# A change to a kernel

A Trainium2 kernel in raw Bass. Each change is traced through the code before it is run; then its result is given, and at the end why.

## The inputs

From the reference program:

~~~python
D_MODEL = 1024
BATCH = 1
SEQ = 256
DEPTH = 2
N_MIXERS = 2
N_CONV = (DEPTH + 1) // 2
N_ATTN = DEPTH // 2
CONV_WIDTH = 31
N_HEADS = 8
HEAD_DIM = D_MODEL // (2 * N_HEADS)
V_DIM = 2 * HEAD_DIM
Q_BLOCK = 128
NUM_BUCKETS = 32
MAX_EXACT = NUM_BUCKETS // 2
MAX_DISTANCE = 128
D_FF = int(math.ceil(8 * D_MODEL / 3 / 256) * 256)
PLE_DIM = 256
EPS = 1e-6
DEPTH_2 = 1
CHUNK = 64
SGU_BLOCK = 128
D_A = 1024
A_GROUPS = 8
A_GROUP_DIM = D_A // A_GROUPS
D_B = 1024
POOL_WINDOWS = (2, 4, 8, 16)
B_GROUPS = len(POOL_WINDOWS)
B_GROUP_DIM = D_B // B_GROUPS
D_C = 1024
CONV_WIDTH_2 = 3
N_BRANCH = 3
SPLIT_SIZES = (D_A, D_A, D_A, D_B, D_B, D_C, D_C, D_C, D_C, N_BRANCH * D_MODEL)
N_IN = sum(SPLIT_SIZES)
SPLIT_OFFSETS = tuple(int(o) for o in np.cumsum(SPLIT_SIZES)[:-1])
RMS_EPS = 1e-6
LN_EPS = 1e-5
_drawn_inputs = setup_inputs
def setup_inputs(seed=0):
    out = dict(first_inputs(seed))
    for name, value in second_inputs(seed + 1).items():
        if name != "x":
            out[name + "_2"] = value
    return out
def setup_inputs(seed=0):
    import zlib
    import numpy as np
    out = dict(_drawn_inputs(seed))
    spreads = {}
    factors = {'conv_b_pw1': 3.064,
     'conv_ln_b': 3.394,
     'attn_q_norm_g': 2.681,
     'attn_k_norm_g': 2.743,
     'attn_lambda_k2': 4.135,
     'ple_norm_g': 5.14,
     'sgu_ln_g_2': 8.0,
     'sgu_ln_b_2': 48.807,
     'sgu_b_2': 8.0,
     'pool_b_2': 8.0,
     'pool_scale_2': 3.62,
     'conv_b_2': 50.073,
     'attn_lambda_k1': 2.856}
    for name, (base, spread) in spreads.items():
        noise = np.random.default_rng([zlib.crc32(name.encode()), seed]).standard_normal(out[name].shape)
        drawn = base * np.exp(spread * noise) if base else spread * noise
        out[name] = __import__('jax').numpy.asarray(drawn.astype(out[name].dtype))
    for name, factor in factors.items():
        out[name] = (out[name] * factor).astype(out[name].dtype)
    return out
~~~

## The kernel

This version passes the check below. Parts that the changes do not touch are left out, as marked.

~~~python
import math
from contextlib import ExitStack
import numpy as np
import concourse.bass as bass
from concourse import mybir
F32 = mybir.dt.float32
F32R = mybir.dt.float32r
I32 = mybir.dt.int32
ALU = mybir.AluOpType
ACT = mybir.ActivationFunctionType
AX = mybir.AxisListType.X
P = 128
SEQ, D = 256, 1024
# ... lines 14 to 19 left out
HD = 64
# ... lines 21 to 26 left out
HALF = 2048
RAW, SPLIT = 4, 3
# ... lines 29 to 36 left out
G, NPIECE = {}, 0
for _name, _n in STREAM:
    G[_name] = NPIECE
    NPIECE += _n
# ... lines 41 to 44 left out
PCOL, PCOLS = {}, 0
# ... lines 46 to 58 left out
def build(nc, ws, x_tok, p_feat, par, rows, lam_rows, rel, onehot, sgu_w, pool_m, toep, u_scr, out):
    ctx = ExitStack()
    with ctx:
# ... lines 62 to 65 left out
        raw = sb("raw", [P, RAW, HALF])
        w_hi = sb("w_hi", [P, SPLIT, HALF], F32R)
        w_lo = sb("w_lo", [P, SPLIT, HALF], F32R)
# ... lines 69 to 73 left out
        prm = sb("prm", [P, PCOLS])
# ... lines 75 to 78 left out
        p_t1 = sb("p_t1", [P, 2, SEQ])
        lam_t = sb("lam_t", [P, 4, HD])
# ... lines 81 to 108 left out
        p_t0 = view(9456, 2, SEQ)
# ... lines 110 to 161 left out
        raw_loaded = [sem(f"raw_loaded{s}") for s in range(RAW)]
        hi_done, lo_done, w_used = sem("hi_done"), sem("lo_done"), sem("w_used")
# ... lines 164 to 167 left out
        def S(name):
            if name not in ev:
                ev[name] = sem(name)
            return ev[name]
        def lo_ready(eng, g):
            if g == 0:
                eng.wait_ge(S("first_lo_b"), 1)
            elif g in POOL_LO:
                eng.wait_ge(S("lo_pool"), POOL_LO.index(g) + 1)
            else:
                eng.wait_ge(lo_done, g - len([p for p in POOL_LO if p < g]))
        def staged(key):
            return stage_x[:, job_no[key], :] if key[0] == "x" else stage[:, job_no[key] % 2, :]
        def col(name, i=0, n=1):
            return prm[:, PCOL[name] + i:PCOL[name] + i + n]
        filled = {}
        jobs = {}
        job_no = {}
        block = ctx.enter_context(nc.Block())
        @block.sync
# ... lines 188 to 194 stand in the diff
                    sp.wait_ge(S("ld_u0"), 128)
                sp.dma_start(raw[:, g % RAW, :], ws[g]).then_inc(raw_loaded[g % RAW], 16)
            for n_ in range(2):
                sp.wait_ge(S("out_ready_0"), n_ + 1)
                sp.dma_start(out[0:P, n_ * 512:(n_ + 1) * 512], av[:, 0, n_ * 512:(n_ + 1) * 512]).then_inc(S("stored"), 16)
            sp.wait_ge(S("out_left"), 1)
            sp.dma_start(out[P:2 * P, 0:512], av[:, 1, 0:512]).then_inc(S("stored"), 16)
            sp.wait_ge(S("stored"), 64)
        def bcast(src, i, n=1):
            return bass.AP(src.tensor, i * D, [[0, P], [D, n], [1, D]]) if n > 1 else \
                bass.AP(src.tensor, i * D, [[0, P], [1, D]])
        @block.tensor
        def _(pe):
            released = [None] * 8
            frees = [0] * 8
            count = {"filled": 0, "gain": 0}
            def begin(b):
                if released[b]:
                    pe.wait_ge(*released[b])
            def end(key, b, ins, piece=None, release=None):
# ... lines 215 to 234 left out
            def token_chunk(key, g0, a_hi, a_lo, ready=None, between=None, release=None, hooks={}, at=0):
                for a in range(2):
                    lo_ready(pe, g0 + a)
                    s = (g0 + a) % SPLIT
                    for t in range(TT):
# ... lines 240 to 244 left out
                        for k in range(4):
                            c = slice(k * 512, (k + 1) * 512)
                            ins = mm3(banks[b][:, :], tok(a_hi, 4 * a + k, t), tok(a_lo, 4 * a + k, t),
                                      w_hi[:, s, c], w_lo[:, s, c], a == 0 and k == 0, a == 1 and k == 3)
# ... lines 249 to 252 left out
                        for step in hooks.get((a, t), ()):
                            step()
# ... lines 255 to 281 left out
            def projection_part(layer, g, b, t, n):
                begin(b)
                for k in range(2):
                    c = slice(k * D + n * 512, k * D + (n + 1) * 512)
                    ins = mm3(banks[b][:, :], tok(z_hi, KB - 2 + k, t), tok(z_lo, KB - 2 + k, t),
                              w_hi[:, g % SPLIT, c], w_lo[:, g % SPLIT, c], k == 0, k == 1)
# ... lines 288 to 296 left out
            def feature_piece(key, g, b, release=None, ready=None):
                lo_ready(pe, g)
                begin(b)
                for c in range(2):
                    for k in range(KB):
# ... lines 302 to 304 left out
                        ins = mm3(banks[b][:, c * SEQ:(c + 1) * SEQ], w_hi[:, g % SPLIT, w], w_lo[:, g % SPLIT, w],
# ... lines 306 to 311 left out
            def ffn(layer, m):
# ... lines 313 to 324 left out
                def down(q):
                    for a in range(2 if q < 5 else 1):
# ... lines 327 to 330 left out
                        for n in range(2):
                            for t in range(TT):
# ... lines 333 to 335 left out
                                for k in range(2):
                                    c = slice(k * D + n * 512, k * D + (n + 1) * 512)
                                    zk = (2 * i + k) % KB
                                    ins = mm3(banks[b][:, :], tok(z_hi, zk, t), tok(z_lo, zk, t),
                                              w_hi[:, g % SPLIT, c], w_lo[:, g % SPLIT, c],
# ... lines 341 to 348 left out
                        if q == 4 and a == 0:
                            hidden_job(GU - 1)
                for i in range(GU):
                    token_chunk(("gu", layer, i), g0 + gu_at(i), x_hi, x_lo, ready=ready_from(m) if i == 0 else None,
                                release=lambda t: (S("hidden"), 2 * (GU * layer + i) + t + 1),
                                between=(lambda: hidden_job(i - 1)) if i else None,
                                hooks=later(m, 1) if i == 0 else {})
                    if i >= 2 and i % 2 == 0:
                        down(i // 2 - 1)
                down(5)
            def ple(layer, m):
                g0 = G[f"ple{layer}"]
                token_chunk(("ple", layer, 0), g0, x_hi, x_lo, ready=ready_from(m), hooks=later(m, 1))
                token_chunk(("ple", layer, 1), g0 + 2, x_hi, x_lo, between=lambda: h_jobs(m + 1, 0))
            def keep_warm(times, b):
                begin(b)
                for _ in range(times):
                    pe.transpose(banks[b][:, 0:P], ident[:, :], ident[:, :])
            def keep_busy(times, b):
                begin(b)
# ... lines 369 to 375 stand in the diff
            pe.wait_ge(S("ld_bias"), 32)
            begin(4)
            end("bias", 4, pe.matmul(banks[4][0:HEADS, 0:384], rel_t[:, :], onehot_t[:, :], start=True, stop=True))
            keep_busy(5, 7)
            def first_piece():
                b = (0, 5)
                for n in range(2):
                    wait_job(("x", n, 0), ("x", n, 1))
                    pe.wait_ge(S(("first_lo_a", "first_lo_b")[n]), 1)
                    for c in range(2):
                        if n == 0:
                            begin(b[c])
                        for k in range(4 * n, 4 * n + 4):
                            w = slice(k * 256 + c * P, k * 256 + (c + 1) * P)
                            ins = mm3(banks[b[c]][:, 0:SEQ], w_hi[:, 0, w], w_lo[:, 0, w], x_hi[:, k, :], x_lo[:, k, :],
                                      k == 0, k == KB - 1)
                end(("pw1", 0), 0, ins, 0, (S("u"), 1))
                released[5] = (S("u"), 1)
            def pw1(f):
                q = PW_AT[f]
# ... lines 396 to 462 left out
            def by_feature(key, g0, release):
                for a in range(2):
                    lo_ready(pe, g0 + a)
                    s = (g0 + a) % SPLIT
                    for k in range(4):
                        z_ready(4 * a + k)
                        for t in range(TT):
# ... lines 470 to 472 left out
                            ins = mm3(banks[t][:, :], tok(z_hi, 4 * a + k, t), tok(z_lo, 4 * a + k, t),
                                      w_hi[:, s, c], w_lo[:, s, c], a == 0 and k == 0, a == 1 and k == 3)
# ... lines 475 to 483 left out
            def logits(hd):
                def go():
                    j, b0 = hd % 4, 4 + 2 * (hd % 2)
                    for c in range(2):
                        begin(b0 + c)
                        r = slice(c * HD, (c + 1) * HD)
                        pe.matmul(banks[b0 + c][:, 0:SEQ], q_f[r, j, P:SEQ], k_f[r, j, :], start=True, stop=True)
                        ins = pe.matmul(banks[b0 + c][:, SEQ:384], q_f[r, j, 0:P], k_f[r, j, 0:P], start=True, stop=True)
                        end(("lg", hd, c), b0 + c, ins, release=(S("lg_read"), 2 * hd + c + 1))
                return go
            def group_logits(hd):
                def go():
                    hg = hd // 4
                    wait_job(("qk", hg, 0, 0), ("qk", hg, 0, 1), ("qk", hg, 1, 0), ("qk", hg, 1, 1))
                    logits(hd)()
                return go
            def weights(hd):
                def go():
                    pe.wait_ge(S("w_mix"), hd + 1)
                    n = job_no[("w", hd)] = len(job_no)
                    b = 2 + n % 2
                    begin(b)
                    for k in range(3):
                        ins = pe.transpose(banks[b][:, k * P:(k + 1) * P], wt[:, hd % 2, k * P:(k + 1) * P], ident[:, :])
                    end(("tr", "w", hd), b, ins, release=(S("w_copied"), hd + 1))
                return go
            def values(pair):
                def go():
# ... lines 512 to 520 stand in the diff
                        pe.matmul(t1, w[:, P:2 * P], vv[:, 1, d], start=False, stop=True)
                        ins = pe.matmul(t0, w[:, 2 * P:3 * P], vv[:, 0, d], start=True, stop=True)
                    end(("pv", pair), b, ins)
                return go
            def qk_jobs(hg, i):
                def go():
                    for t in range(TT):
                        transpose_job(("qk", hg, i, t), qk_t[:, i, t, :], (S("qk_normed"), 4 * hg + 2 * i + t + 1), False)
                return go
            g = G["qkv"]
            token_chunk(("q", 0), g, x_hi, x_lo, ready=ready_from(2), hooks=later(2, 1))
            token_chunk(("k", 0), g + 2, x_hi, x_lo)
            token_chunk(("q", 1), g + 4, x_hi, x_lo,
                        hooks={(0, 1): [qk_jobs(0, 0)], (1, 0): [qk_jobs(0, 1)], (1, 1): [group_logits(0), logits(1)]})
            token_chunk(("k", 1), g + 6, x_hi, x_lo,
                        hooks={(0, 0): [logits(2)], (0, 1): [weights(0)], (1, 0): [logits(3)]})
            token_chunk(("v", 0), g + 8, x_hi, x_lo, release=lambda t: (S("v_copied"), t + 1),
                        hooks={(0, 0): [weights(1)], (0, 1): [qk_jobs(1, 0)], (1, 0): [weights(2)]})
# ... lines 539 to 545 stand in the diff
                    transpose_job(("o", n, t), oo[:, t, n * 512:(n + 1) * 512], (S("o_normed"), 2 * n + t + 1), False)
            projection(1, G["proj1"], (4, 5, 6, 7), between=lambda: o_jobs(0))
            def o_ready(a, t):
                wait_job(("o", a, t))
            token_chunk(("wo", 0), G["wo"], z_hi, z_lo, ready=o_ready, hooks={(0, 0): [lambda: o_jobs(1)]}, release=h_release(3, 0))
            token_chunk(("wo", 1), G["wo"] + 2, z_hi, z_lo, between=lambda: h_jobs(3, 0), release=h_release(3, 1))
            ffn(1, 3)
            ple(1, 4)
            for name in ("av", "au"):
                for n in range(2):
                    token_chunk((name, n), G[name] + 2 * n, x_hi, x_lo,
                                ready=ready_from(5) if name == "av" and n == 0 else None,
                                hooks=later(5, 1) if name == "av" and n == 0 else {})
            begin(4)
            pe.wait_ge(S("diag"), 2)
            for t in range(TT):
                ins = pe.matmul(banks[4][:, t * P:(t + 1) * P], ones[:, :], diag[:, t, :], start=True, stop=True)
            end("r_row", 4, ins)
            token_chunk(("az", 0), G["az"], x_hi, x_lo)
            pe.wait_ge(S("sgu_masked"), 1)
# ... lines 566 to 613 left out
            for n in range(2):
                for t in range(TT):
                    b = 4 * n + t
                    begin(b)
                    for w in (2 * n, 2 * n + 1):
                        for k in range(2):
                            c = slice((2 * w + k) * 256, (2 * w + k + 1) * 256)
                            ins = mm3(banks[b][:, (w % 2) * 256:(w % 2 + 1) * 256], tok(z_hi, 2 * w + k, t),
                                      tok(z_lo, 2 * w + k, t), w_hi[:, g % SPLIT, c], w_lo[:, g % SPLIT, c],
# ... lines 623 to 643 left out
        def take(eng, key):
            s, v, b, _ = filled[key]
            eng.wait_ge(s, v)
            return banks[b], bank_free[b]
        def freed(eng, key):
            eng.wait_ge(*filled[key][3])
        @block.gpsimd
        def _(pool):
            n = [0]
            def link(ins):
                n[0] += 1
                ins.then_inc(pool_step, 1)
                pool.wait_ge(pool_step, n[0])
            link(pool.memset(ident[:, :], 0.0))
            pool.affine_select(out=ident[:, :], in_=ident[:, :], compare_op=ALU.not_equal, fill=1.0, base=0,
                               pattern=[[-1, P]], channel_multiplier=1).then_inc(S("consts"), 1)
            pool.memset(ones[:, :], 1.0).then_inc(S("consts"), 1)
            pool.memset(inv_d, 1.0 / D).then_inc(S("consts"), 1)
            pool.memset(u_pad[:, :, TAPS - 1 + SEQ:PADDED], 0.0)
            pool.memset(u_pad[:, :, 0:TAPS - 1], 0.0).then_inc(S("consts"), 1)
# ... lines 664 to 670 stand in the diff
            def build_taps(i):
                at = PCOL["dw_q"] + ROUNDS * QUADS * i
                pool.tensor_tensor(taps_of[:, i, :, :, :].rearrange("p q j c -> p (q j) c"),
                                   lanes.unsqueeze(1).to_broadcast([P, ROUNDS * QUADS, LANE]),
                                   prm[:, at:at + ROUNDS * QUADS].unsqueeze(2).to_broadcast([P, ROUNDS * QUADS, LANE]),
                                   ALU.mult).then_inc(S("taps_built"), 1)
            def low(g):
                pool.wait_ge(hi_done, g + 1)
                pool.tensor_tensor(w_lo[:, g % SPLIT, :], raw[:, g % RAW, :], w_hi[:, g % SPLIT, :].bitcast(F32),
# ... lines 680 to 689 stand in the diff
            low(4)
            build_taps(0)
            low(5)
            build_taps(1)
            pool.wait_ge(S("p_hi"), 1)
            pool.tensor_tensor(z_lo[:, KB - 2:KB, :], p_t0, z_hi[:, KB - 2:KB, :].bitcast(F32), ALU.subtract) \
                .then_inc(S("p_split"), 1)
            pool.dma_start(row_b2, bcast(rows, 0)).then_inc(S("ld_b2"), 16)
            low(6)
            build_taps(2)
            low(7)
            build_taps(3)
            low(8)
            pool.wait_ge(S("conv"), 2)
            link(pool.tensor_tensor(y_part, y[:, 0, :], y[:, 1, :], ALU.add))
            pool.wait_ge(S("conv_pe"), 1)
            link(pool.tensor_tensor(y_part, y_part, y[:, 4, :], ALU.add))
            low(9)
            pool.wait_ge(S("conv"), 3)
            pool.tensor_tensor(y_part, y_part, y[:, 2, :], ALU.add).then_inc(S("y_part"), 1)
# ... lines 710 to 725 left out
            pool.dma_start(toep_t[:, :, 0:SEQ], bass.AP(toep.tensor, P - 1, [[383, P], [P * 384, HEADS], [1, SEQ]])) \
                .then_inc(S("ld_toep"), 16)
            pool.dma_start(toep_t[:, :, SEQ:384], bass.AP(toep.tensor, 2 * P - 1, [[383, P], [P * 384, HEADS], [1, P]])) \
# ... lines 729 to 739 left out
            for n_ in range(4):
                pool.wait_ge(S("qk_ss"), 2 * n_ + 2)
                c = slice(16 + 16 * (n_ % 2), 32 + 16 * (n_ % 2))
                link(pool.tensor_scalar(qk_v, st[:, c], 1.0 / HD, EPS, ALU.mult, ALU.add))
# ... lines 744 to 757 left out
            pool.wait_ge(S("lo_pool"), len(POOL_LO))
            pool.wait_ge(S("r_done"), 6)
            pool.memset(sgu_t[HD:P, :, 0:HD], 0.0).then_inc(S("sgu_masked"), 1)
            pool.wait_ge(S("h_done"), 24)
            pool.dma_start(pm, pool_m).then_inc(S("ld_pm"), 16)
            pool.wait_ge(S("sgu_ready"), 2)
            pool.dma_start(pool_row, bcast(rows, 3, 2)).then_inc(S("ld_pool"), 16)
            for t in range(TT):
                for q in range(2):
                    freed(pool, ("mixed", t, q))
            pool.dma_start(final_row, bcast(rows, 5)).then_inc(S("ld_final"), 16)
            for t in range(TT):
                pool.wait_ge(S("h_ss"), 25 + t)
                link(pool.tensor_scalar(st2[:, 58 + t:59 + t], st[:, t:t + 1], D * EPS, None, ALU.add))
            for t in range(TT):
                pool.wait_ge(S("h_ss"), 27 + t)
                link(pool.tensor_tensor(st[:, 8 + t:9 + t], st2[:, 58 + t:59 + t], st[:, 2 + t:3 + t], ALU.add))
                pool.tensor_tensor(st2[:, 12 + t:13 + t], st[:, 8 + t:9 + t], st2[:, 56:57], ALU.pow).then_inc(S("out_r"), 1)
        @block.scalar
        def _(act):
            fed = [0]
            def feed(to):
                while fed[0] <= min(to, NPIECE - 1):
                    g = fed[0]
                    act.wait_ge(raw_loaded[g % RAW], 16 * (g // RAW + 1))
                    if g >= SPLIT:
                        act.wait_ge(w_used, g - SPLIT + 1)
                    act.activation(w_hi[:, g % SPLIT, :], raw[:, g % RAW, :], ACT.Copy).then_inc(hi_done, 1)
                    fed[0] += 1
            def ahead(g):
                feed(g + SPLIT - 1)
            tables = [0]
            def table(func):
                c = 10 + tables[0]
                tables[0] += 1
                act.activation(st[:, c:c + 1], ident[:, 0:1], func)
            def split_hi(key, dst, k0, w):
                freed(act, ("tr",) + key)
                src = staged(key).rearrange("p (k c) -> p k c", k=4)
                act.activation(dst[:, k0:k0 + 4, w], src, ACT.Copy).then_inc(S("t_hi"), 1)
            def h_split(m, n):
                for t in range(TT):
                    split_hi((m, n, t), x_hi, 4 * n, slice(t * P, (t + 1) * P))
            def scaled_hi(m, n, t, gname):
                bank, _ = take(act, ("tr", m, n, t))
                for k in range(4):
                    ins = act.activation(x_hi[:, 4 * n + k, t * P:(t + 1) * P], bank[:, k * P:(k + 1) * P], ACT.Copy,
                                         scale=col(gname, 4 * n + k))
# ... lines 806 to 816 left out
            def plain_hi(key, dst, k0, w):
                bank, _ = take(act, ("tr",) + key)
                src = bank[:, :].rearrange("p (k c) -> p k c", k=4)
                act.activation(dst[:, k0:k0 + 4, w], src, ACT.Copy).then_inc(S("t_hi"), 1)
            def ffn(layer, m, gname):
                g0 = G[f"ffn{layer}"]
                def hidden_hi(i):
                    bank, _ = take(act, ("tr", "hid", layer, i))
                    k0 = (2 * i) % KB
                    act.activation(z_hi[:, k0:k0 + 2, :], bank[:, :].rearrange("p (k s) -> p k s", k=2),
                                   ACT.Copy).then_inc(S("t_hi"), 1)
# ... lines 828 to 857 left out
            def ple(layer, m):
                g0 = G[f"ple{layer}"]
                for n in range(2):
                    ahead(g0 + 2 * n)
                    if n:
                        h_split(m + 1, 0)
                        h_stats(m + 1, 0)
                    ahead(g0 + 2 * n + 1)
                    for t in range(TT):
                        bank, free = take(act, (("ple", layer, n), t))
                        if n == 0 and t == 0:
                            act.wait_ge(S("r_done"), m + 1)
                        if n:
                            act.wait_ge(S("gate_used"), 4 * layer + t + 1)
                        act.activation(gate_t[:, t, :], bank[:, :], ACT.Sigmoid,
                                       scale=st2[:, 2 * m + t:2 * m + t + 1]).then_inc(free, 1)
                h_stats(m + 1, 1)
                split_hi((m + 1, 1, 0), x_hi, 4, slice(0, P))
                feed(g0 + 6)
                split_hi((m + 1, 1, 1), x_hi, 4, slice(P, 2 * P))
            def p_split(layer):
                act.wait_ge(S(f"ld_p{layer}"), 16)
                act.activation(z_hi[:, KB - 2:KB, :], p_t1[:, :, :] if layer else p_t0, ACT.Copy).then_inc(S("p_hi"), 1)
            def proj_copy(layer):
                for t in range(TT):
# ... lines 883 to 889 stand in the diff
                act.wait_ge(S(f"ld_h{t}"), 16)
                act.activation(sq_x[:, t, :], h[:, t, :], ACT.Square, accum_out=st[:, 80 + t:81 + t]) \
                   .then_inc(S("x_ss"), 1)
# ... lines 893 to 908 stand in the diff
                if q >= 2:
                    act.wait_ge(S("u"), q - 1)
                src = bank[:, SEQ:2 * SEQ] if q else banks[5][:, 0:SEQ]
                act.activation(sig[:, q % 2, :], src, ACT.Sigmoid, bias=col("b_g", f)).then_inc(S("sig"), 1)
            def conv_out(f):
                bank, _ = take(act, ("conv", f))
                act.activation(y[:, f, :], bank[:, 0:SEQ], ACT.Identity, bias=col("dw_b", f)).then_inc(S("conv_pe"), 1)
            act.wait_ge(S("consts"), 4)
            def store(f):
                act.wait_ge(S("u"), PW_AT[f] + 1)
                act.dma_start(u_scr[f - CONV_PE], u_pad[:, slot[f], :]).then_inc(S("u_out"), 16)
            def spread(f):
                i = f - CONV_PE
                act.wait_ge(S("u_out"), 16 * (i + 1))
                if i >= 3:
                    take(act, ("conv", f - 3))
                for t0 in range(4):
                    act.dma_start(u_rows[i % 3][t0 * LANE:(t0 + 1) * LANE, :, :],
                                  bass.AP(u_scr.tensor, i * P * PADDED + t0, [[PADDED, LANE], [LANE * PADDED, QUADS], [1, SPREAD]])) \
                       .then_inc(S(f"ld_u{i % 3}"), 16)
# ... lines 929 to 961 left out
            for t, n_ in ((0, 0), (0, 1)):
                bank, free = take(act, ("proj", 0, t, n_))
                act.activation(pp[:, t, n_ * 512:(n_ + 1) * 512], bank[:, :], ACT.Copy).then_inc(free, 1)
            for i, (f0, f1) in enumerate(BLOCKS):
# ... lines 966 to 972 left out
                act.activation(z_hi[:, f0:f1, :], v_f[:, f0:f1, :], ACT.Copy).then_inc(S("v_hi"), 1)
            feed(G["pw2"] + 2)
            for t, n_ in ((1, 0), (1, 1)):
                bank, free = take(act, ("proj", 0, t, n_))
                act.activation(pp[:, t, n_ * 512:(n_ + 1) * 512], bank[:, :], ACT.Copy).then_inc(free, 1)
            ahead(G["pw2"] + 2)
            ahead(G["pw2"] + 3)
            h_split(0, 0)
            h_stats(0, 0)
            h_stats(0, 1)
            h_split(0, 1)
# ... lines 984 to 992 left out
            def qk_evac(hg, i, between=None):
                for t in range(TT):
# ... lines 995 to 999 left out
                    act.activation(qk_t[:, i, t, :], bank[:, :], ACT.Copy, scale=st2[:, 4 + t:5 + t]).then_inc(free, 1)
# ... lines 1001 to 1005 left out
            def qk_features(hg, i):
                for t in range(TT):
# ... lines 1008 to 1010 left out
                    act.activation((q_f, k_f)[i][:, :, t * P:(t + 1) * P],
                                   bank[:, :].rearrange("p (j s) -> p j s", j=4), ACT.Copy,
                                   scale=st[:, 92 + i:93 + i]).then_inc(free, 1)
            def exps(hd):
                act.wait_ge(S("lg_read"), 2 * hd + 2)
                v, c0 = lg[hd % 2], 4 * (hd % 2)
# ... lines 1017 to 1020 left out
            def weights(hd):
                bank, free = take(act, ("tr", "w", hd))
                act.activation(w_f[hd], bank[:, 0:384], ACT.Copy).then_inc(S("w_copied"), 1)
            def v_evac(hg, t):
                bank, free = take(act, (("v", hg), t))
                act.activation(vv[:, t, hg * 512:(hg + 1) * 512], bank[:, :], ACT.Copy, scale=st2[:, 4 + t:5 + t]) \
                   .then_inc(S("v_copied"), 1)
            def o_squares(pair):
                freed(act, ("pv", pair))
                for j in range(4):
                    t, hd, n_ = j // 2, 2 * pair + j % 2, 4 * pair + j
                    if n_ >= 2:
                        act.wait_ge(S("o_ss"), n_ - 1)
                    act.activation(sq_o[:, j % 2, :], oo[:, t, hd * P:(hd + 1) * P], ACT.Square,
                                   accum_out=st[:, 48 + 8 * (hd // 4) + 4 * t + hd % 4:
                                                49 + 8 * (hd // 4) + 4 * t + hd % 4]).then_inc(S("o_ss"), 1)
            def o_hi(n):
                for t in range(TT):
                    bank, _ = take(act, ("tr", "o", n, t))
                    act.activation(z_hi[:, 4 * n:4 * n + 4, t * P:(t + 1) * P], bank[:, :].rearrange("p (k c) -> p k c", k=4),
                                   ACT.Copy, scale=st[:, 95:96]).then_inc(S("t_hi"), 1)
# ... lines 1042 to 1052 left out
            weights(0)
# ... lines 1054 to 1056 left out
            weights(1)
# ... lines 1058 to 1062 left out
            weights(2)
# ... lines 1064 to 1067 left out
            weights(3)
# ... lines 1069 to 1071 left out
            weights(4)
            v_evac(1, 1)
            exps(7)
            weights(5)
            weights(6)
            o_squares(0)
            weights(7)
# ... lines 1079 to 1088 left out
            h_split(3, 0)
# ... lines 1090 to 1092 left out
            h_split(3, 1)
# ... lines 1094 to 1128 left out
            evac("bp", ACT.Copy, av, extra=lambda n, t: freed(act, ("mixed", 1, 1)))
            for n in range(2):
                if n:
                    for w in range(4):
                        bank, _ = take(act, ("pool", w))
                        act.activation(z_hi[:, 2 * w:2 * w + 2, :], bank[:, :].rearrange("p (k s) -> p k s", k=2),
                                       ACT.Copy).then_inc(S("t_hi"), 1)
# ... lines 1136 to 1158 left out
            for j in range(KB):
# ... lines 1160 to 1165 left out
                act.activation(c_h[:, s, :], bank[:, 0:SEQ], ACT.Copy).then_inc(S("c_hc"), 1)
# ... lines 1167 to 1170 left out
                act.activation(z_hi[:, j, :], c_f[:, s, :], ACT.Copy).then_inc(S("yc_hi"), 1)
# ... lines 1172 to 1184 left out
            ahead(NPIECE)
            h_stats(6, 0)
            def out_half(t, n_):
# ... lines 1188 to 1190 left out
                act.activation(av[:, t, c], av[:, t, c], ACT.Copy, scale=st2[:, 12 + t:13 + t]).then_inc(S(f"out_ready_{t}"), 1)
# ... lines 1192 to 1199 left out
        def _(dve):
            fed = [0]
# ... lines 1202 to 1206 left out
            def feed(to):
                while fed[0] <= min(to, NPIECE - 1):
                    g = fed[0]
                    fed[0] += 1
                    if g in POOL_LO:
                        continue
                    dve.wait_ge(hi_done, g + 1)
                    dve.tensor_tensor(w_lo[:, g % SPLIT, :], raw[:, g % RAW, :], w_hi[:, g % SPLIT, :].bitcast(F32),
                                      ALU.subtract).then_inc(lo_done, 1)
            def ahead(g):
                feed(g + SPLIT - 1)
            def rsqrt(src, v, yy, tmp, scale, eps, done, fill={}):
# ... lines 1219 to 1228 left out
                for j, step in enumerate(steps):
                    for i in range(len(src)):
                        if j:
                            dve.wait_ge(dve_step, at[i])
                        ins = step(i)
# ... lines 1234 to 1254 left out
            def split_lo(key, hi, lo, k0, w):
# ... lines 1256 to 1260 left out
                dve.tensor_tensor(lo[:, k0:k0 + 4, w], staged(key).rearrange("p (k c) -> p k c", k=4),
                                  hi[:, k0:k0 + 4, w].bitcast(F32), ALU.subtract).then_inc(S("x_split"), 1)
            def scaled_lo(m, n, t, gname):
# ... lines 1264 to 1267 left out
                for k in range(4):
                    w = slice(t * P, (t + 1) * P)
                    ins = dve.scalar_tensor_tensor(out=x_lo[:, 4 * n + k, w], in0=bank[:, k * P:(k + 1) * P],
                                                   scalar=col(gname, 4 * n + k), in1=x_hi[:, 4 * n + k, w].bitcast(F32),
                                                   op0=ALU.mult, op1=ALU.subtract)
                ins.then_inc(S("x_split"), 1)
            def h_split(m, n, gname):
                for t in range(TT):
                    gain_block((m, n, t), col(gname, 4 * n, 4))
                    if n and m in BY_TILE:
                        split_lo((m, n, t), x_hi, x_lo, 4 * n, slice(t * P, (t + 1) * P))
                for t in range(0 if n and m in BY_TILE else TT):
                    split_lo((m, n, t), x_hi, x_lo, 4 * n, slice(t * P, (t + 1) * P))
            def plain_lo(key, hi, lo, k0, w):
# ... lines 1282 to 1284 left out
                dve.tensor_tensor(lo[:, k0:k0 + 4, w], bank[:, :].rearrange("p (k c) -> p k c", k=4),
                                  hi[:, k0:k0 + 4, w].bitcast(F32), ALU.subtract).then_inc(free, 1)
            def ffn(layer, m, gname):
                g0 = G[f"ffn{layer}"]
                def hidden_lo(i):
# ... lines 1290 to 1293 left out
                    dve.tensor_tensor(z_lo[:, k0:k0 + 2, :], bank[:, :].rearrange("p (k s) -> p k s", k=2),
                                      z_hi[:, k0:k0 + 2, :].bitcast(F32), ALU.subtract).then_inc(free, 1)
# ... lines 1296 to 1328 left out
            def ple(layer, m, gname):
                g0 = G[f"ple{layer}"]
                for n in range(2):
                    ahead(g0 + 2 * n)
                    if n:
                        h_split(m + 1, 0, gname)
                    ahead(g0 + 2 * n + 1)
                    for t in range(TT):
                        freed(dve, (("ple", layer, n), t))
                        c = slice(n * 512, (n + 1) * 512)
                        dve.tensor_tensor(prod_t[:, t, :], gate_t[:, t, :], pp[:, t, c], ALU.mult).then_inc(S("gate_used"), 1)
                        dve.wait_ge(S("gate_used"), 4 * layer + 2 * n + t + 1)
                        dve.tensor_tensor(h[:, t, c], h[:, t, c], prod_t[:, t, :], ALU.add).then_inc(S("h_done"), 1)
                h_split(m + 1, 1, gname)
                feed(g0 + 6)
            def p_split(layer):
                dve.wait_ge(S("p_hi"), layer + 1)
                dve.tensor_tensor(z_lo[:, KB - 2:KB, :], p_t1[:, :, :] if layer else p_t0, z_hi[:, KB - 2:KB, :].bitcast(F32),
                                  ALU.subtract).then_inc(S("p_split"), 1)
            dve.wait_ge(S("consts"), 1)
            dve.tensor_reduce(lanes, ident[:, :].rearrange("p (s c) -> p c s", s=QUADS), AX, ALU.add).then_inc(S("lanes"), 1)
            dve.wait_ge(S("ld_par"), 16)
            dve.wait_ge(S("x_ss"), 2)
            dve.wait_ge(S("x_r"), 1)
# ... lines 1353 to 1361 stand in the diff
            for t in range(TT):
                gain_block(("x", 1, t), col("conv_g", 4, 4))
            for t in range(TT):
                split_lo(("x", 1, t), x_hi, x_lo, 4, slice(t * P, (t + 1) * P))
            feed(2)
            dve.wait_ge(S("consts"), 4)
            def gated(f):
                q = PW_AT[f]
                bank, free = take(dve, ("pw1", f))
                dve.wait_ge(S("sig"), q + 1)
                if f == CONV_PE + 3:
                    dve.wait_ge(S("u_out"), 16)
                dve.scalar_tensor_tensor(out=u_pad[:, slot[f], TAPS - 1:TAPS - 1 + SEQ], in0=bank[:, 0:SEQ], scalar=col("b_a", f),
                                         in1=sig[:, q % 2, :], op0=ALU.add, op1=ALU.mult).then_inc(S("u"), 1)
            def taps_on_vector(f, side):
                last = [0, 0]
                dve.wait_ge(S("u"), PW_AT[f] + 1)
                if f:
                    dve.wait_ge(S("conv"), f)
                sums = (banks[6][:, 0:SEQ], banks[6][:, SEQ:2 * SEQ])
# ... lines 1382 to 1411 left out
            for i in range(4):
                k = slice(2 * i, 2 * i + 2)
                dve.tensor_tensor(y[:, k, :], y[:, k, :], bank[:, 0:SEQ].unsqueeze(1).to_broadcast([P, 2, SEQ]),
                                  ALU.subtract).then_inc(S("centred"), 1)
# ... lines 1416 to 1431 left out
            def v_split(i):
# ... lines 1433 to 1435 left out
                dve.tensor_tensor(z_lo[:, k, :], v_f[:, k, :], z_hi[:, k, :].bitcast(F32), ALU.subtract) \
# ... lines 1437 to 1450 left out
            h_split(0, 0, "ffn_g0")
# ... lines 1452 to 1455 left out
            h_split(0, 1, "ffn_g0")
            ffn(0, 0, "ple_g0")
            dve.wait_ge(S("ld_lam"), 16)
            link(dve.tensor_tensor(lam_t[:, 0:4:2, :], lam_t[:, 0:4:2, :], lam_t[:, 1:4:2, :], ALU.mult))
            dve.tensor_reduce(st[:, 88:90], lam_t[:, 0:4:2, :], AX, ALU.add).then_inc(S("lam_sum"), 1)
            dve.tensor_scalar(st[:, 92:93], col("q_g"), HD ** -0.5, None, ALU.mult).then_inc(S("attn_small"), 1)
# ... lines 1462 to 1466 left out
            link(dve.tensor_tensor(st[:, 94:95], st[:, 91:92], st[:, 90:91], ALU.subtract))
# ... lines 1468 to 1470 left out
            def qk_sums(hg, i):
                for t in range(TT):
                    dve.wait_ge(S("qk_sq"), 4 * hg + 2 * i + t + 1)
                    c = 16 + 16 * i + 8 * t
                    dve.tensor_reduce(st[:, c:c + 8], sq_t[:, t, :].rearrange("p (g d) -> p g d", d=HD), AX, ALU.add) \
                       .then_inc(S("qk_ss"), 1)
            def qk_norm(hg, i):
                dve.wait_ge(S("qk_r"), 2 * hg + i + 1)
                for t in range(TT):
                    v = qk_t[:, i, t, :].rearrange("p (g d) -> p g d", d=HD)
                    c = 16 + 16 * i + 8 * t
                    dve.tensor_tensor(v, v, st2[:, c:c + 8].unsqueeze(2).to_broadcast([P, 8, HD]), ALU.mult) \
                       .then_inc(S("qk_normed"), 1)
            def masked(hd):
                v, c0 = lg[hd % 2], 64 + 4 * (hd % 2)
                if hd >= 2:
                    dve.wait_ge(S("w_mix"), hd - 1)
                for c in range(2):
                    bank, _ = take(dve, ("lg", hd, c))
                    for lo, w, k0, a in ((c * SEQ, SEQ, 0, 2 + c), (2 * SEQ + c * P, P, SEQ, c)):
                        ins = dve.tensor_tensor_reduce(v[:, lo:lo + w], bank[:, k0:k0 + w], toep_t[:, hd, k0:k0 + w],
                                                       -1.0, 3.0e38, ALU.add, ALU.min, st[:, c0 + a:c0 + a + 1])
                    ins.then_inc(S("lg_read"), 1)
            def mix(hd):
                dve.wait_ge(S("exps"), hd + 1)
                s, v, p = st[:, 72 + 4 * (hd % 2):76 + 4 * (hd % 2)], lg[hd % 2], hd % 2
                link(dve.reciprocal(rec[:, hd, :], s))
                link(dve.scalar_tensor_tensor(out=st2[:, 52 + 2 * p:54 + 2 * p], in0=rec[:, hd, 1:4:2], scalar=st[:, 94:95],
                                              in1=s[:, 0:4:2], op0=ALU.mult, op1=ALU.mult))
                if hd >= 2:
                    take(dve, ("tr", "w", hd - 2))
# ... lines 1502 to 1506 left out
            def o_evac(pair):
                bank, free = take(dve, ("pv", pair))
                dve.tensor_tensor(oo[:, :, 2 * pair * P:(2 * pair + 2) * P].rearrange("p t (h d) -> p t h d", h=2),
                                  bank[:, :].rearrange("p (t h d) -> p t h d", t=TT, h=2),
                                  rec[:, 2 * pair:2 * pair + 2, 0:4:2].rearrange("p h t -> p t h").unsqueeze(3)
# ... lines 1512 to 1518 left out
            def o_split(n_):
                for t in range(TT):
# ... lines 1521 to 1524 left out
                    dve.scalar_tensor_tensor(out=z_lo[:, k, c], in0=bank[:, :].rearrange("p (k c) -> p k c", k=4),
                                             scalar=st[:, 95:96], in1=z_hi[:, k, c].bitcast(F32), op0=ALU.mult,
                                             op1=ALU.subtract).then_inc(free, 1)
# ... lines 1528 to 1576 left out
            h_split(3, 0, "ffn_g1")
# ... lines 1578 to 1580 left out
            h_split(3, 1, "ffn_g1")
# ... lines 1582 to 1640 left out
            for w in range(4):
# ... lines 1642 to 1644 left out
                dve.tensor_tensor(z_lo[:, 2 * w:2 * w + 2, :], bank[:, :].rearrange("p (k s) -> p k s", k=2),
                                  z_hi[:, 2 * w:2 * w + 2, :].bitcast(F32), ALU.subtract).then_inc(free, 1)
# ... lines 1647 to 1685 left out
            for j in range(KB):
# ... lines 1687 to 1709 left out
                dve.tensor_tensor(z_lo[:, j, :], c_f[:, s, :], z_hi[:, j, :].bitcast(F32), ALU.subtract) \
# ... lines 1711 to 1749 left out
def kernel(**inputs):
# ... lines 1751 to 1753 left out
    ws = np.empty((NPIECE, P, HALF), np.float32)
# ... lines 1755 to 1758 left out
    def chunks(name, w):
        for i in range(w.shape[1] // 512):
            for k in range(2):
                ws[G[name] + 2 * i + k] = rows_cols(w, 4 * k, 4, slice(i * 512, (i + 1) * 512))
    pw1 = a["conv_w_pw1"][0]
    for q, f in enumerate(PW_ORDER):
        ws[G["pw1"] + q] = rows_cols(pw1, 0, KB, slice(f * P, (f + 1) * P), slice(D + f * P, D + (f + 1) * P))
    chunks("pw2", a["conv_w_pw2"][0])
    for l in range(2):
        ws[G[f"proj{l}"]] = rows_cols(a["ple_w_proj"][l], 0, 2, slice(0, D))
# ... lines 1769 to 1771 left out
        for i in range(GU):
            for k in range(2):
                ws[g0 + gu_at(i) + k] = rows_cols(both, 4 * k, 4, slice(i * 512, (i + 1) * 512))
            at = down_at(i // 2) + i % 2 if i < 10 else 32
            ws[g0 + at] = rows_cols(a["ffn_w_down"][l], 2 * i, 2, slice(0, D))
    qkv = a["attn_w_qkv"][0]
    order = [m * D + hg * 512 for m, hg in ((0, 0), (1, 0), (0, 1), (1, 1), (2, 0), (2, 1))]
    for i, c in enumerate(order):
        for k in range(2):
            ws[G["qkv"] + 2 * i + k] = rows_cols(qkv, 4 * k, 4, slice(c, c + 512))
# ... lines 1782 to 1785 left out
    for j in range(KB):
        for k, (one, two) in enumerate([(5, 7), (6, 8)]):
            ws[G["cc"] + 2 * j + k] = rows_cols(w_in, 0, KB, slice(one * D + j * P, one * D + (j + 1) * P),
                                                slice(two * D + j * P, two * D + (j + 1) * P))
    ws[G["poolw"]] = a["pool_w_2"][0].reshape(4, 2, P, 256).transpose(2, 0, 1, 3).reshape(P, HALF)
# ... lines 1791 to 1794 left out
    par = np.zeros((P, PCOLS), np.float32)
    def features(name, v):
        v = v.reshape(-1, P).T
        par[:, PCOL[name]:PCOL[name] + v.shape[1]] = v
# ... lines 1799 to 1814 left out
    par[:, PCOL["dw_w"]:PCOL["dw_w"] + KB * TAPS] =         a["conv_dw_w"][0].reshape(TAPS, KB, P).transpose(2, 1, 0).reshape(P, KB * TAPS)
    quads = np.zeros((4 * ROUNDS, D), np.float32)
    quads[0:TAPS] = a["conv_dw_w"][0]
    par[:, PCOL["dw_q"]:PCOL["dw_q"] + 4 * 32] = quads[:, CONV_PE * P:].reshape(ROUNDS, 4, 4, QUADS, LANE) \
        .transpose(1, 4, 2, 0, 3).reshape(P, 4 * 32)
    par[:, PCOL["c3_w"]:PCOL["c3_w"] + 24] = a["conv_w_2"][0].reshape(3, KB, P).transpose(2, 1, 0).reshape(P, 24)
    onehot, pool_m = constants()
    x = a["x"][0]
    arrays = {
        "ws": ws, "x_tok": x,
        "p_feat": a["p"][:, 0].transpose(0, 2, 1).reshape(2, 2, P, SEQ).transpose(0, 2, 1, 3),
        "par": par,
        "rows": np.concatenate([a["conv_b_pw2"], a["sgu_ln_g_2"], a["sgu_ln_b_2"], a["pool_b_2"], a["pool_scale_2"],
                                a["final_g_2"][None]]),
        "lam_rows": np.concatenate([a["attn_lambda_q1"], a["attn_lambda_k1"], a["attn_lambda_q2"],
# ... lines 1830 to 1841 left out
~~~

## The check

Each version is built for the chip and then run in the instruction-level simulator with its race detector on. The run must end, and the outputs must be finite and agree with the reference within bounds. A version can fail by a data race, a semaphore race, a deadlock, NaN or inf, wrong values, a read of memory that it has not written, or a refusal by the build. The simulator fills memory that was never written with NaN and refuses most reads of bytes that still belong to an earlier tile. The race detector takes semaphore waits and drains, with what follows from them, as order. Queue order serves between TensorE's matmuls and transposes, except in the row-tile case below; on another engine it does not order a compute instruction's write after an earlier compute instruction's read, whatever the distance. It also counts as data races, when nothing orders them, two engines on one PSUM bank and 32-partition quadrant, reads included; two matmuls from different row tiles of one tiling mode into one bank and quadrant; and two Pool instructions in which different Q7 cores both read or both write the same 16 partitions, the cores being counted from each operand's start partition. A wait on an engine's compute instruction covers its earlier compute instructions. Most reads of SBUF or PSUM bytes last written under another tensor's name are refused, padding included.

## Change 1, to the kernel above

~~~diff
--- before.py
+++ after.py
@@ -188,7 +188,10 @@
         def _(sp):
             for t in range(TT):
                 sp.dma_start(h[:, t, :], x_tok[t * P:(t + 1) * P, :]).then_inc(S(f"ld_h{t}"), 16)
-            for g in range(NPIECE):
+            sp.dma_start(prm[:, :], par).then_inc(S("ld_par"), 16)
+            sp.dma_start(raw[:, 0, 0:D], ws[0][:, 0:D]).then_inc(S("raw_first"), 16)
+            sp.dma_start(raw[:, 0, D:HALF], ws[0][:, D:HALF]).then_inc(raw_loaded[0], 16)
+            for g in range(1, NPIECE):
                 if g >= RAW:
                     lo_ready(sp, g - RAW)
                 if g == HELD_PIECE:
@@ -369,7 +372,7 @@
                 for _ in range(times):
                     pe.matmul(banks[b][:, 0:P], ones[:, :], ident[:, :], start=True, stop=True)
             pe.wait_ge(S("consts"), 4)
-            keep_busy(23, 7)
+            keep_busy(19, 7)
             for n in range(2):
                 for t in range(TT):
                     transpose_job(("x", n, t), x_s[:, t, n * 512:(n + 1) * 512], (S(("x_scaled", "x_scaled_1")[t]), 1), True)
@@ -512,9 +515,9 @@
                     b = pair % 2
                     begin(b)
                     pe.wait_ge(S("v_copied"), 2 * (pair // 2) + 2)
-                    pe.wait_ge(S("w_copied"), 2 * pair + 2)
                     for i in range(2):
                         hd = 2 * pair + i
+                        pe.wait_ge(S("w_copied"), hd + 1)
                         w, d = w_f[hd], slice(hd * P, (hd + 1) * P)
                         t0, t1 = banks[b][:, i * P:(i + 1) * P], banks[b][:, (2 + i) * P:(3 + i) * P]
                         pe.matmul(t1, w[:, 0:P], vv[:, 0, d], start=True, stop=False)
@@ -539,7 +542,7 @@
             token_chunk(("v", 1), g + 10, x_hi, x_lo, release=lambda t: (S("v_copied"), t + 3),
                         hooks={(0, 0): [qk_jobs(1, 1)], (0, 1): [group_logits(4), logits(5)],
                                (1, 0): [weights(3), logits(6)], (1, 1): [weights(4), logits(7)]})
-            for step in (values(0), weights(5), weights(6), values(1), weights(7), values(2), values(3)):
+            for step in (values(0), weights(5), values(1), weights(6), values(2), weights(7), values(3)):
                 step()
             def o_jobs(n):
                 for t in range(TT):
@@ -664,7 +667,6 @@
             link(pool.memset(st2[:, 56:58], -0.5))
             pool.dma_start(rel_t[:, :], rel).then_inc(S("ld_bias"), 16)
             pool.dma_start(onehot_t[:, :], onehot).then_inc(S("ld_bias"), 16)
-            pool.dma_start(lam_t[:, :, :], bass.AP(lam_rows.tensor, 0, [[0, P], [HD, 4], [1, HD]])).then_inc(S("ld_lam"), 16)
             pool.wait_ge(S("x_ss"), 2)
             link(pool.tensor_scalar(st2[:, 60:62], st[:, 80:82], 1.0 / D, EPS, ALU.mult, ALU.add))
             pool.tensor_tensor(st2[:, 48:50], st2[:, 60:62], st2[:, 56:58], ALU.pow).then_inc(S("x_r"), 1)
@@ -680,10 +682,13 @@
                                    ALU.subtract).then_inc(S("lo_pool"), 1)
             pool.wait_ge(S("ld_par"), 16)
             pool.wait_ge(S("lanes"), 1)
-            pool.wait_ge(S("first_lo_a"), 1)
+            pool.wait_ge(S("first_hi"), 1)
+            pool.tensor_tensor(w_lo[:, 0, 0:D], raw[:, 0, 0:D], w_hi[:, 0, 0:D].bitcast(F32), ALU.subtract) \
+                .then_inc(S("first_lo_a"), 1)
             pool.wait_ge(hi_done, 1)
             pool.tensor_tensor(w_lo[:, 0, D:HALF], raw[:, 0, D:HALF], w_hi[:, 0, D:HALF].bitcast(F32), ALU.subtract) \
                 .then_inc(S("first_lo_b"), 1)
+            pool.dma_start(lam_t[:, :, :], bass.AP(lam_rows.tensor, 0, [[0, P], [HD, 4], [1, HD]])).then_inc(S("ld_lam"), 16)
             pool.wait_ge(lo_done, 1)
             low(2)
             low(3)
@@ -883,7 +888,6 @@
                     for n in range(2):
                         bank, free = take(act, ("proj", layer, t, n))
                         act.activation(pp[:, t, n * 512:(n + 1) * 512], bank[:, :], ACT.Copy).then_inc(free, 1)
-            act.dma_start(prm[:, :], par).then_inc(S("ld_par"), 16)
             act.wait_ge(S("consts"), 1)
             table(ACT.Sigmoid)
             for t in range(TT):
@@ -893,16 +897,16 @@
             act.wait_ge(S("ld_par"), 16)
             act.wait_ge(S("x_r"), 1)
             act.activation(x_s[:, 0, :], h[:, 0, :], ACT.Copy, scale=st2[:, 48:49]).then_inc(S("x_scaled"), 1)
+            act.wait_ge(S("raw_first"), 16)
+            act.activation(w_hi[:, 0, 0:D], raw[:, 0, 0:D], ACT.Copy).then_inc(S("first_hi"), 1)
+            h_split("x", 0)
+            act.wait_ge(raw_loaded[0], 16)
+            act.activation(w_hi[:, 0, D:HALF], raw[:, 0, D:HALF], ACT.Copy).then_inc(hi_done, 1)
+            fed[0] = 1
+            h_split("x", 1)
+            feed(2)
             act.dma_start(p_t0, p_feat[0]).then_inc(S("ld_p0"), 16)
             act.dma_start(p_t1[:, :, :], p_feat[1]).then_inc(S("ld_p1"), 16)
-            act.wait_ge(raw_loaded[0], 16)
-            act.activation(w_hi[:, 0, 0:D], raw[:, 0, 0:D], ACT.Copy).then_inc(S("first_hi"), 1)
-            h_split("x", 0)
-            act.activation(w_hi[:, 0, D:HALF], raw[:, 0, D:HALF], ACT.Copy).then_inc(hi_done, 1)
-            fed[0] = 1
-            feed(1)
-            h_split("x", 1)
-            feed(2)
             def sigmoid(f):
                 q = PW_AT[f]
                 bank, _ = take(act, ("pw1", f))
@@ -1353,9 +1357,6 @@
             dve.tensor_scalar(x_s[:, 1, :], h[:, 1, :], st2[:, 49:50], None, ALU.mult).then_inc(S("x_scaled_1"), 1)
             for t in range(TT):
                 gain_block(("x", 0, t), col("conv_g", 0, 4))
-            dve.wait_ge(S("first_hi"), 1)
-            dve.tensor_tensor(w_lo[:, 0, 0:D], raw[:, 0, 0:D], w_hi[:, 0, 0:D].bitcast(F32), ALU.subtract) \
-                .then_inc(S("first_lo_a"), 1)
             fed[0] = 1
             for t in range(TT):
                 split_lo(("x", 0, t), x_hi, x_lo, 0, slice(t * P, (t + 1) * P))
~~~

### Trace

1. The hunks in order.
   - SP: `par` and piece 0 (two column halves) are loaded here, on `ld_par`, new `raw_first` and `raw_loaded[0]`; the loop starts at 1.
   - PE: `keep_busy(23, 7)` becomes 19, bank 7.
   - `values`: one `w_copied` wait per head.
   - The tail order of `values`/`weights` changes; banks 0 to 3.
   - Pool: the `lam_t` DMA leaves its early place.
   - Pool: takes over the first half of `w_lo[:, 0]` (`first_lo_a`) after `first_hi`; the `lam_t` DMA comes after the second half.
   - ACT: the `par` DMA goes.
   - ACT: the halves of piece 0 are waited for separately, and `feed(1)` before `h_split("x", 1)` goes; `p_t0`/`p_t1` DMAs after `feed(2)`.
   - DVE: the `first_hi` wait and first-half subtraction go.

2. Piece 0 load. `raw[:, 0, 0:D]` signals `raw_first` 16 and `raw[:, 0, D:HALF]` signals `raw_loaded[0]` 16. They are separate semaphores, so completions out of order cannot fill each other's count; the Trainium skill's DMA page asks for exactly that. Does `raw_loaded` still count right? Piece 4 has slot 0 and ACT waits 16*(4//4+1)=32: 16 from the half, 16 from piece 4. Piece 8 waits 48. Slots 1 to 3 start from pieces 1 to 3 as before. Could piece 4's increment meet ACT's first wait for 16? SP issues piece 4 only after `lo_ready(sp, 0)`, that is `first_lo_b` >= 1. Pool gives that after `hi_done` >= 1, which ACT gives after that very wait. Closed.

3. Overwriting `raw[:, 0]` with piece 4. Its readers are ACT's two copies and Pool's two subtractions. `first_lo_b` covers Pool's earlier `first_lo_a` subtraction. `hi_done` >= 1 covers both ACT copies. The first DMA's write is before `first_hi` through `raw_first`. Every earlier access is ordered.

4. `prm` readers. ACT has `act.wait_ge(S("ld_par"), 16)`, Pool has it before `build_taps`, and DVE has it before `gain_block`. The single producer gives 16. SP waits on nothing before issuing it. Closed.

5. The first half on Pool. Output is `w_lo[:, 0, 0:D]`, inputs `raw` and `w_hi` bitcast to F32, all SBUF: the same form as the second half, legal for GpSimd. `first_hi` follows ACT's copy and, through it, `raw_first`. The second subtraction touches columns D:HALF only; both start at partition 0, so no core crosses another's partitions. There is no read after write between them.

6. PE `first_piece`. For n=0, k=0..3, columns are 0..1023: it waits `first_lo_a`, which implies `first_hi`, so both `w_hi` and `w_lo` halves are written. For n=1, k=4..7, columns are 1024..2047: `first_lo_b` implies `hi_done` 1. Slot 0 is next written for piece 3: ACT waits `w_used` >= 1 and Pool `low(3)` waits `hi_done` >= 4. Closed.

7. Is there a cycle at the start? Pool computes `x_r` after `x_ss` 2, then waits `ld_par`, `lanes`, `first_hi`. DVE gives `lanes` before waiting for anything but `consts`. ACT gives `x_scaled` after `x_r`, then `first_hi` after `raw_first`. ACT's `h_split("x", 0)` waits for DVE's `gain_block("x", 0, t)`, which needs the PE transposes, which need `x_scaled` and `x_scaled_1`; DVE gives the latter after `x_r`. None of these needs Pool's `first_lo_a`. ACT then gives `hi_done` 1 and enters `h_split("x", 1)`. DVE reaches `gain_block("x", 1, t)` after `split_lo("x", 0, t)`, whose high parts ACT has written already. ACT `feed(2)` handles pieces 1 and 2, below SPLIT, so no `w_used` wait arises. DVE `feed(2)` skips piece 2 as Pool's (`low(2)`), and piece 1 waits `hi_done` 2. Pool's `lo_done` 1 follows, then `low(2)` on `hi_done` 3. The chain runs out. The counts of `t_hi` and `hi_done` keep their order.

8. Did Pool's old wait on DVE's `first_lo_a` protect a later Pool write, for instance `build_taps` into a possibly shared area? `build_taps(0)` stands after `pool.wait_ge(lo_done, 1)`, which comes from DVE's `feed(2)` after all x gains and splits. That covers more than the removed wait did. Between, Pool writes only `w_lo` and starts the DMA into `lam_t`, a tensor of its own from `sb("lam_t", ...)`.

9. `lam_t`. The DMA writes later; DVE's first printed read follows `dve.wait_ge(S("ld_lam"), 16)`. Pool reaches the DMA early, right after `first_lo_b`. No cycle.

10. `p_t0` is `view(9456, 2, SEQ)`, sharing bytes with others. Its DMA now starts later on the same ACT queue, so whatever ordered it before still does, plus more. Readers are ACT's `p_split`, after `ld_p0` or `ld_p1`, and Pool's `z_lo` subtraction, after `p_hi`. ACT's `feed(2)` before it needs only loads 1 and 2. A writer of these bytes that formerly had to come after the copy still comes after `ld_p0` through that reader. No fault shown.

11. `keep_busy(19, 7)`. Each matmul is start and stop into bank 7 and the result has no reader; inputs `ones` and `ident` are covered by `consts` 4. Fewer repetitions carry no order.

12. `w_copied` per head. For pair 0: head 0 waits 1, head 1 waits 2. Pair 3: 7 and 8. ACT increments in head order 0..7, and the copy of head hd makes it hd+1. Each `w_f[hd]` read is covered. The first matmul of the second head has start set while the bank holds finished groups of the first head. By the Trainium skill's PSUM page that clears written-bits, not data; the `t1` pair closes before `t0` opens, and no group spans heads. A wait between them changes nothing.

13. Tail order: v0, w5, v1, w6, v2, w7, v3. Banks for `weights` come from `len(job_no)`; `values` adds no entry, so w5, w6, w7 keep banks and `w_copied` releases. `values` alternates banks 0 and 1 in the same order, so `frees` agree.
   - v1: needs `v_copied` 4 and `w_copied` 4. ACT has `weights(3)`, `weights(4)`, `v_evac(1, 1)` before `weights(5)`, so neither depends on w6.
   - w6: `w_mix` 7; mix(6) takes ("tr","w",4), issued earlier.
   - v2: `w_copied` 5 and 6 come from ACT `weights(4)`, `weights(5)`, before `weights(6)`. Its bank 0 needs `o_evac(0)`.

14. Can `o_evac(0)` wait for w7, now behind v2? ACT runs `o_squares(0)`, which waits for `freed(act, ("pv", 0))`, before `weights(7)`, so `w_copied` 8 cannot be a prerequisite. Printed `mix(7)` takes ("tr","w",5), issued before v1, and `exps(7)`, which ACT runs before `weights(5)`. `o_evac` itself takes ("pv", 0) only in its printed lines. DVE's call order is left out, but no printed helper asks for ("tr","w",7). Then w7 waits `w_mix` 8, and v3 needs `w_copied` 8 and bank 1 from `o_evac(1)`, whose v1 is issued. No cycle found.

15. Lost order: v1 no longer implies transpose w6, nor v2 transpose w7. The printed `wt` writer goes by ("tr","w",hd-2), not by `pv`. v3 still follows w7, so anything after the attention keeps its cover.

16. Weighing: every removed wait has a stronger replacement. The riskiest new access is PE reading `w_lo[:, 0, 0:D]`, now written by Pool, closed by `pe.wait_ge(S(("first_lo_a", "first_lo_b")[n]), 1)`; second is v2 ahead of w7, closed by ACT's `o_squares(0)` before `weights(7)` and by `mix(7)` taking only head 5. The forecast is a pass, with the unseen DVE call order as the remaining doubt.

Verdict before the run: it passes the check (chance of passing: 90 in 100).

### Result

The version passed the check. It also gave the right result on a Trainium2 chip.

## Why change 1 passed

A near version failed with a semaphore race:

~~~text
SemaphoreRace: Activation (I-6513) waits for semaphore $100 raw_loaded0 >= 16, which can be met by SP (I-55) (incremented it to 16) and also by SP (I-56) (incremented it to 32): on hardware the wait may pass after either.
~~~

From that version to this one:

~~~diff
--- before.py
+++ after.py
@@ -190,6 +190,6 @@
                 sp.dma_start(h[:, t, :], x_tok[t * P:(t + 1) * P, :]).then_inc(S(f"ld_h{t}"), 16)
             sp.dma_start(prm[:, :], par).then_inc(S("ld_par"), 16)
-            for c in (slice(0, D), slice(D, HALF)):
-                sp.dma_start(raw[:, 0, c], ws[0][:, c]).then_inc(raw_loaded[0], 16)
+            sp.dma_start(raw[:, 0, 0:D], ws[0][:, 0:D]).then_inc(S("raw_first"), 16)
+            sp.dma_start(raw[:, 0, D:HALF], ws[0][:, D:HALF]).then_inc(raw_loaded[0], 16)
             for g in range(1, NPIECE):
                 if g >= RAW:
@@ -785,5 +785,5 @@
                 while fed[0] <= min(to, NPIECE - 1):
                     g = fed[0]
-                    act.wait_ge(raw_loaded[g % RAW], 16 * (g // RAW + (1 if g % RAW else 2)))
+                    act.wait_ge(raw_loaded[g % RAW], 16 * (g // RAW + 1))
                     if g >= SPLIT:
                         act.wait_ge(w_used, g - SPLIT + 1)
@@ -898,7 +898,8 @@
             act.wait_ge(S("x_r"), 1)
             act.activation(x_s[:, 0, :], h[:, 0, :], ACT.Copy, scale=st2[:, 48:49]).then_inc(S("x_scaled"), 1)
-            act.wait_ge(raw_loaded[0], 16)
+            act.wait_ge(S("raw_first"), 16)
             act.activation(w_hi[:, 0, 0:D], raw[:, 0, 0:D], ACT.Copy).then_inc(S("first_hi"), 1)
             h_split("x", 0)
+            act.wait_ge(raw_loaded[0], 16)
             act.activation(w_hi[:, 0, D:HALF], raw[:, 0, D:HALF], ACT.Copy).then_inc(hi_done, 1)
             fed[0] = 1
~~~

The easiest place to break was the load of piece 0, now split into two DMAs whose halves ACT waits for separately. ACT may copy `raw[:, 0, 0:D]` only when that half has landed.

This version gives the halves different semaphores: the first raises `S("raw_first")`, the second `raw_loaded[0]`. So `act.wait_ge(S("raw_first"), 16)` can be met by one DMA only. `act.wait_ge(raw_loaded[0], 16)` is met by the second half only, since piece 4, the next on that semaphore, is issued after `lo_ready(sp, 0)`, and so after `first_lo_b`, `hi_done` and that same wait.

The near version put both halves on `raw_loaded[0]` and waited for 16 before the first copy. Its message says the wait "can be met by SP (I-55) (incremented it to 16) and also by SP (I-56) (incremented it to 32)"; these are likely the two half loads. The rule that a wait must not be open to an increment ordered neither after the wait nor after the increments it counted is the checker's. The DMA page gives the chip's reason: each DMA adds 16 from engines that finish independently, so two in flight on one semaphore can fill each other's count. A stale first half on a chip is therefore possible in the near version (not run).

With one increment on `raw_loaded[0]` for piece 0, `16 * (g // RAW + 1)` also stays right: 16, then 32 for piece 4.

The trace in hindsight. Step 2 decided it: separate semaphores for the halves, and piece 4's increment shown to follow ACT's wait for 16. Its counts recount correctly: 16, 32 and 48 for pieces 0, 4 and 8. Steps 5 and 6 rightly close the move of `first_lo_a` to Pool.

Step 8 holds for `build_taps`; the `first_lo_b` subtraction and the `lam_t` DMA stand before the `lo_done` wait, and are safe by `hi_done` and by `lam_t` being its own tensor.

Step 13's number for v1 is right: its explicit wait asks for `v_copied` 2 only, since `2 * (pair // 2) + 2` is 2 for pair 1, but `begin(b)` on bank 1 waits for 4, the release `t + 3` of ("v", 1) at t = 1. The order it argues for still holds. Step 16 is false in "every removed wait has a stronger replacement": the wait for `w_copied` >= `2 * pair + 2` became a weaker one, `hd + 1`, before the first head of a pair. That is enough, as step 12 shows, because that head reads only its own `w_f[hd]`.

Step 10 (who else uses the bytes of `p_t0`) and step 14 (DVE's call order) rested partly on left-out lines; the pass settles both for the simulator.

To carry over. When one load is split into two DMAs whose parts are waited for separately, check that each part has its own semaphore or that the later part is issued only after the earlier one has landed, and recount every later wait on the semaphore that the whole load used to raise.
